# A change to a kernel

A Trainium2 kernel in raw Bass. Each change is traced through the code before it is run; then its result is given, and at the end why.

## The inputs

From the reference program:

~~~python
D_MODEL = 1024
BATCH = 1
SEQ = 256
DEPTH = 2
D_SSD = D_MODEL
SSD_HEADDIM = 64
SSD_HEADS = D_SSD // SSD_HEADDIM
SSD_GROUPS = 4
HEADS_PER_GROUP = SSD_HEADS // SSD_GROUPS
SSD_STATE = 128
CHUNK = 128
CONV_WIDTH = 3
CONV_XBC = D_SSD + 2 * SSD_GROUPS * SSD_STATE
D_SC = D_MODEL
SC_GROUPS = 16
D_MIX = D_SSD + D_SC
D_FF = ((8 * D_MODEL // 3 + 255) // 256) * 256
RMS_EPS = 1e-5
DT_MIN = 1e-3
DT_MAX = 1e-1
IN_COLS = D_SSD + CONV_XBC + 2 * SSD_HEADS + 3 * D_SC
SPLIT_POINTS = (D_SSD,
                D_SSD + CONV_XBC,
                D_SSD + CONV_XBC + SSD_HEADS,
                D_SSD + CONV_XBC + 2 * SSD_HEADS,
                D_SSD + CONV_XBC + 2 * SSD_HEADS + D_SC,
                D_SSD + CONV_XBC + 2 * SSD_HEADS + 2 * D_SC)
_first_inputs = first_inputs
_narrow_inputs = first_inputs
CONV_CH = D_MODEL // 2
CONV_WIDTH_2 = 31
DIFF_QK_DIM = 64
DIFF_V_DIM = 2 * DIFF_QK_DIM
DIFF_HEADS = D_MODEL // 256
MOBA_HEAD_DIM = 64
MOBA_TOPK = 3
def setup_inputs(seed=0):
    out = dict(first_inputs(seed))
    for name, value in second_inputs(seed + 1).items():
        if name != "x":
            out[name + "_2"] = value
    return out
def setup_inputs(seed=0):
    import zlib
    import numpy as np
    out = dict(_drawn_inputs(seed))
    spreads = {}
    factors = {'b_gate_2': 8.0,
     'conv_b_2': 8.0,
     'conv_ln_g_2': 199.419,
     'conv_ln_b_2': 200.0,
     'lam_q1_2': 6.345,
     'lam_k1_2': 8.0,
     'lam_q2_2': 7.489,
     'lam_k2_2': 200.0,
     'diff_subln_g_2': 200.0,
     'b_ff1_2': 7.892,
     'b_ff2_2': 2.874}
    for name, (base, spread) in spreads.items():
        noise = np.random.default_rng([zlib.crc32(name.encode()), seed]).standard_normal(out[name].shape)
        drawn = base * np.exp(spread * noise) if base else spread * noise
        out[name] = __import__('jax').numpy.asarray(drawn.astype(out[name].dtype))
    for name, factor in factors.items():
        out[name] = (out[name] * factor).astype(out[name].dtype)
    return out
~~~

## The kernel

This version passes the check below. Parts that the changes do not touch are left out, as marked.

~~~python
import math
from contextlib import ExitStack
import numpy as np
import concourse.bass as bass
from concourse import mybir
SEQ = 256
D = 1024
P = 128
DEPTH = 2
TOK = SEQ // P
EPS = 1e-5
HEADS = 16
# ... lines 13 to 20 left out
TAPS = 31
# ... lines 22 to 28 left out
RAW = 3
SPL = 2
RING = 4
# ... lines 32 to 81 left out
        self.engine, self.sem, self.n = engine, sem, 0
# ... lines 83 to 123 left out
    out += [("gate", w_in, 0, 8, 4096 + 256 * j, 256) for j in range(12)]
    out += [("diff", diff, 0, 4, 512 * j, 512) for j in range(2)]
    out += [("moba", moba, 0, 4, 512 * j, 512) for j in range(2)]
    out += [("conv", conv, 0, 4, 256 * j, 256) for j in range(4)]
    out += [("w_o", w_o, 4 * k, 4, 512 * half, 512) for k in range(2) for half in range(2)]
    return out, ff1, ff2
def columns(chunks, c):
# ... lines 131 to 139 stand in the diff
U2_WO = U2_OUT + 12
U2_FF = U2_WO + 4
U2 = U2_FF + FF2_PAIRS
N_ROW_DMAS = 6
N_FFN_ROW_DMAS = 3 + 4
N_SECOND_ROW_DMAS = 11 + 1 + 1
P1_LATE = P1["ffn_w"]
# ... lines 147 to 149 left out
UB2 = DEPTH * U1
# ... lines 151 to 160 left out
FIRST_BLOCK = FIRST_SCORES + 4
CONV_TILES = CONV_CH // P
def build(nc, a, consts, out):
# ... lines 164 to 166 left out
    with ExitStack() as ctx:
        def sb(name, shape, dt=f32, c=ctx):
            return c.enter_context(nc.sbuf_tensor(name, shape, dt))
        def sem(name):
            return ctx.enter_context(nc.semaphore(name))
# ... lines 172 to 193 left out
        tmp = [sb(f"pair{i}", [P, 2, SEQ]) for i in range(5)]
# ... lines 195 to 206 left out
        with ExitStack() as c1:
            xdt = sb("x_times_dt", [P, 2, TOK, D], c=c1)
            xbc = sb("xbc", [P, XBC_TILES, SEQ], c=c1)
            zz = sb("z_gate", [P, 8, SEQ], c=c1)
# ... lines 211 to 238 left out
        ring_banks = ctx.enter_context(nc.psum_tensor("ring_banks", [P, 4, 512], f32))
        ring = [ring_banks[:, i, :] for i in range(4)]
        def wide_bank(u, m):
            return ring[2 * (u % 2) + m]
        def wide_high(u):
            return ring_banks[:, 2 * (u % 2):2 * (u % 2) + 2, 0:SEQ]
        def wide_low(u):
            return ring_banks[:, 2 * (u % 2):2 * (u % 2) + 2, SEQ:2 * SEQ]
# ... lines 247 to 253 left out
        hi_done, w_ready, chunk_done, ring_free = sem("hi_done"), sem("w_ready"), sem("chunk_done"), sem("ring_free")
# ... lines 255 to 260 left out
        pc_ready, conv_mid, th_ready = sem("pc_ready"), sem("conv_mid"), sem("th_ready")
# ... lines 262 to 276 left out
        block_scales = sem("block_scales")
        halves_swapped = [sem(f"halves_swapped{i}") for i in range(2)]
        s_done, smax, e_done, p_done, pT_done, pt_copied, pv_done = (sem("s_done"), sem("smax"), sem("e_done"), sem("p_done"),
                                                                    sem("pT_done"), sem("pt_copied"), sem("pv_done"))
        ob_ready, osq, o_scaled, o_turned, o_hi, diff_ready = (sem("ob_ready"), sem("osq"), sem("o_scaled"), sem("o_turned"),
                                                              sem("o_hi"), sem("diff_ready"))
        m_hi, moba_ready = sem("m_hi"), sem("moba_ready")
# ... lines 284 to 289 stand in the diff
        waited = sem("waited")
        block = ctx.enter_context(nc.Block())
        def unit(x, t, half):
            return x[:, t, 512 * half:512 * half + 512]
        def K(name, n=128, off=0):
            return kc[:, KC[name] + off:KC[name] + off + n]
        def p1(name, i=0):
# ... lines 297 to 317 left out
        list1, up_w, down_w = chunks_first(a)
        list2, ff1_w, ff2_w = chunks_second(a)
        @block.sync
        def _(sp):
# ... lines 322 to 325 left out
            def load(c, cx, view, l, k0, nk, col, n):
                s = c % RAW
                sp.wait_ge(w_ready, (cx + c) * 2 + 2)
                sp.sem_inc(waited, 1)
# ... lines 330 to 336 left out
            def swap_halves(i, l):
                sp.wait_ge(act_read, l * 16 + (i + 5 if i < 4 else i + 7))
                sp.sem_inc(waited, 1)
# ... lines 340 to 343 left out
                sp.sem_inc(waited, 1)
# ... lines 345 to 352 left out
            for i, done in enumerate((first_half_loaded, raw_loaded[0])):
                dst = raw[:, 0:1, 1024 * i:1024 * (i + 1)].rearrange("p a (k n) -> p a k n", k=4)
                sp.dma_start(dst, list1[0][1][:, ds(0, 1), ds(4 * i, 4), ds(COL_XBC, 256)]).then_inc(done, 16)
            for l in range(DEPTH):
                cx = l * C1
                for c, (_, view, k0, nk, col, n) in enumerate(list1):
                    if c == ROW_SLOTS[0] + 2:
                        sp.wait_ge(sums_ready, l + 1)
                        sp.sem_inc(waited, 1)
                        for d in range(2):
                            sp.dma_start(row_store[l, d], sums[16 * d:16 * d + 16, d, :]).then_inc(sums_stored, 16)
                    if c == ROW_SLOTS[0] + 3:
                        sp.wait_ge(sums_stored, 32 * (l + 1))
                        sp.sem_inc(waited, 1)
                        load_head_rows(0, l)
                    if c - 6 in ROW_SLOTS[:-1]:
                        p = ROW_SLOTS.index(c - 6) + 1
                        sp.wait_ge(exp_ready, l * 16 + 2 * p)
                        sp.sem_inc(waited, 1)
# ... lines 372 to 403 left out
            for l in range(DEPTH):
                cx = l * C2 + CB2
                for c, (_, view, k0, nk, col, n) in enumerate(list2):
# ... lines 407 to 409 left out
                    if c == 29:
                        sp.wait_ge(s_done, l * 16 + 16)
                        sp.sem_inc(waited, 1)
                        scale_row(ln1_rows[:, 0, :], layer_of("ln1_g_2", l), ln1_rows_loaded)
                        scale_row(ln1_rows[:, 1, :], layer_of("ln1_b_2", l), ln1_rows_loaded)
                    if c == 31:
                        sp.wait_ge(pv_done, l * 12 + 12)
                        sp.sem_inc(waited, 1)
# ... lines 418 to 420 left out
                sp.sem_inc(waited, 1)
# ... lines 422 to 435 left out
        def _(pe):
# ... lines 437 to 446 left out
            def gemm(c, cx, u, ux, o, nk, n, xh, xl, x0=0):
                def target(m):
                    return o[m // 2][:, (m % 2) * SEQ:(m % 2 + 1) * SEQ]
                if u is not None:
                    pe.wait_ge(ring_free, ux + u + 1)
# ... lines 452 to 465 left out
            def gemm_paced(c, cx, freed, left, right, base):
                pe.wait_ge(ring_free, freed)
# ... lines 468 to 487 left out
            def gemm_wide(c, cx, freed, v):
                pe.wait_ge(ring_free, freed)
                for i in range(2):
                    high(c, cx, i)
                    for m in range(2):
                        for k in range(4 * i, 4 * i + 4):
                            wh, wl = tile(c, k * 256 + m * P)
                            add(wide_bank(v, m), wh, inputs[:, k, :, :].rearrange("p a t -> p (a t)"), k == 0)
                for i in range(2):
                    low(c, cx, i)
                    for m in range(2):
                        for k in range(4 * i, 4 * i + 4):
                            wh, wl = tile(c, k * 256 + m * P)
                            last = add(wide_bank(v, m)[:, 0:SEQ], wl, nh[:, k, :], False, k == 7)
                last.then_inc(chunk_done, 1)
# ... lines 503 to 544 left out
            def gemm_tokens(c, cx, u, ux, o):
                pe.wait_ge(ring_free, ux + u + 1)
# ... lines 547 to 652 left out
            def turn_params():
                pe.wait_ge(rows_loaded, 16 * N_ROW_DMAS)
                for i in range(DEPTH):
                    last = nc.tensor.transpose(ring[0][:, i * P:(i + 1) * P], prow[:, 3 * i, :], ident)
# ... lines 657 to 681 left out
            pe.sem_inc(chunk_done, SPL)
            pe.wait_ge(zero_ready, 2)
            keep_clock(22, ring[3])
            pe.wait_ge(ident_loaded, 16)
            for l in range(DEPTH):
                cx, ux = l * C1, l * U1
# ... lines 688 to 690 left out
                narrow_paced(0, cx, ux + 1, ring[0], l * 16)
# ... lines 692 to 748 left out
                def slot(c):
                    if c in PAIR_SLOTS:
                        heads(PAIR_SLOTS.index(c))
                    if c in SUM_SLOTS:
                        group_norm(SUM_SLOTS[c])
                    if c in SPREAD_SLOTS:
                        group_spread(SPREAD_SLOTS[c])
# ... lines 756 to 761 stand in the diff
                    if c == 5:
                        pe.wait_ge(dta_ready, l + 1)
                        pe.sem_inc(waited, 1)
                        for i in range(2):
                            for t in range(TOK):
                                k = 2 * i + t
                                last = nc.tensor.transpose(acc[0][:, k * 32:(k + 1) * 32], dta[:, i, t * P:(t + 1) * P],
                                                           kc[0:32, KC["ident"]:KC["ident"] + 32])
                        last.then_inc(dtT, 1)
                    if c == 6:
                        pe.wait_ge(dtok_ready, l + 1)
                        pe.wait_ge(const_loaded, 16)
                        pe.sem_inc(waited, 1)
# ... lines 775 to 786 left out
                assert u == U1_OUT
                for q in range(4):
                    half = q % 2
                    pe.wait_ge(ring_free, ux + u + 2 * half + 2)
                    pe.wait_ge(mixsc_ready, l * 4 + 2 + 2 * (q // 2))
                    gemm_out(25 + q, cx, ring[2 * half:2 * half + 2], 8 + 4 * (q // 2), q < 2, False)
                    slot(25 + q)
                for q in range(4):
                    half = q % 2
                    pe.wait_ge(mixssd_ready, l * 4 + 2 + 2 * (q // 2))
                    gemm_out(29 + q, cx, ring[2 * half:2 * half + 2], 4 * (q // 2), False, q >= 2, out_mid if q >= 2 else None)
# ... lines 798 to 803 left out
                gemm_wide(C1_FFN + 1, cx, ux + u + 2, u + 1)
                for j in range((FF_PAIRS - 1) // 2):
                    for i in range(2):
                        c, x = C1_FFN + 2 + 3 * i, cx + j * 6
                        v, y = U1_FFN + 2 + 2 * i, ux + j * 4
                        gemm_wide(c, x, y + v + 3, v)
                        if i == 1 and j == (FF_PAIRS - 1) // 2 - 1:
                            pe.wait_ge(ring_free, y + v + 4)
# ... lines 812 to 817 left out
                        else:
                            gemm_wide(c + 1, x, y + v + 4, v + 1)
                        down(c + 2, x, 2 * i, i == 0 and j == 0, l * FF_PAIRS + j * 2 + (i + 1))
                down_last(C1 - 1, cx, 0, l * FF_PAIRS + FF_PAIRS)
                keep_clock(10, ring[1])
            for l in range(DEPTH):
# ... lines 824 to 866 left out
                def attention(c):
                    m, late = divmod(c - FIRST_BLOCK, 2)
# ... lines 869 to 915 left out
                def branch(c, x0):
                    u = U2_OUT + 2 * (c - 28)
                    pe.wait_ge(ring_free, ux + u + (3 if c == 28 else 2))
# ... lines 919 to 936 left out
                for q in range(4):
                    half = q % 2
                    pe.wait_ge(ring_free, ux + (U2_WO + 2 * half + 2))
# ... lines 940 to 959 left out
        def _(pool):
# ... lines 961 to 1035 left out
            for l in range(DEPTH):
                spread_roots(4 * DEPTH + 2 * l, 8)
                spread_roots(4 * DEPTH + 2 * l + 1, TOK)
                for m in range(4):
                    pool.wait_ge(ring_free, l * U2 + (UB2 + U2_OUT + 4 + m + RING + 1))
# ... lines 1041 to 1048 left out
        def _(act):
            chain = Chain(act, act_chain)
            A = nc.scalar.activation
            def split_hi(c, cx, cr, n=1024, halves=(0, 1)):
                s, t = c % RAW, c % SPL
                if halves == (0,):
                    act.wait_ge(first_half_loaded, 16)
                else:
                    act.wait_ge(raw_loaded[s], cr * 16 + 16 * (c // RAW + 1))
                act.wait_ge(chunk_done, cx + (c + 1))
                for i in halves:
                    A(whi[:, t, i * n:(i + 1) * n], raw[:, s, i * n:(i + 1) * n], ACT.Copy).then_inc(hi_done, 1)
            def multiplied(c, cx):
                act.wait_ge(chunk_done, cx + (c + SPL + 1))
            def square_sum(t, half):
                A(unit(n_tok, t, half), unit(h, t, half), ACT.Square, accum_out=norm_small[:, half, t:t + 1]).then_inc(ss_ready, 1)
            def scale_first(r):
                act.wait_ge(rstd_ready, r - 2 * DEPTH)
                for half in range(2):
                    o, x, y = unit(n_tok, 0, half), unit(h, 0, half), norm_small[:, 3, 0:1]
                    A(o, x, ACT.Identity, bias=norm_small[:, 5, 0:1], scale=y).then_inc(n_first, 1)
# ... lines 1070 to 1079 left out
            def input_hi(r, weight):
                for i, k in enumerate(TRANSPOSED):
# ... lines 1082 to 1086 left out
                    A(nh[:, k, :], acc[k // 2][:, (k % 2) * SEQ:(k % 2 + 1) * SEQ], ACT.Copy, scale=p1(weight, k)).then_inc(n_hi, 1)
            def shifted_hi(r, gain, bias):
                for i, k in enumerate(TRANSPOSED):
# ... lines 1090 to 1092 left out
                    else:
# ... lines 1094 to 1096 left out
                        chain(A(y, acc[k // 2][:, (k % 2) * SEQ:(k % 2 + 1) * SEQ], ACT.Identity, bias=bias(k), scale=gain(k)))
                        chain.sync()
                    A(nh[:, k, :], y, ACT.Copy).then_inc(n_hi, 1)
            def second_params():
                act.wait_ge(pt_ready, 3)
                act.wait_ge(zero_ready, 3)
                for l in range(1, DEPTH):
                    off = 2 * (l - 1) * P + P2["ln2_g"]
                    chain(A(in_cols[:, l, :, :].rearrange("p a b -> p (a b)"), ring[3][:, off:off + 16], ACT.Copy))
                chain(A(in_cols[:, 0, 0, :], ring[3][:, 109:117], ACT.Copy))
                for l in range(DEPTH):
                    off = 2 * l * P
                    chain(A(pall2[:, l, 0:32], ring[3][:, off:off + 32], ACT.Copy, scale=0.5))
                    chain(A(pall2[:, l, 32:109], ring[3][:, off + 32:off + 109], ACT.Copy))
                    chain(A(pall2[:, l, 109:233], ring[3][:, off + P:off + P + 124], ACT.Copy, scale=0.5))
# ... lines 1112 to 1114 left out
            def load_in_col(l):
                A(in_col[:].rearrange("p a b -> p (a b)"), in_cols[:, ds(l, 1), :, :].rearrange("p l a b -> p (l a b)"), ACT.Copy).then_inc(in_col_ready, 1)
            for l in range(DEPTH):
                cx, cr, ux = l * C1, l * (C1 // RAW), l * U1
                A(pc1[:, 0:P1_LATE], pall1[:, ds(l, 1), 0:P1_LATE].rearrange("p a n -> p (a n)"), ACT.Copy).then_inc(pc_ready, 1)
                act.wait_ge(pc_ready, l * 2 + 1)
                input_hi(l * 2, "norm1")
                split_hi(1, cx, cr, columns(list1, 1))
                if l == 0:
                    act.wait_ge(pt_ready, 2)
                    for q in range(DEPTH):
                        for i in range(2):
                            off, n = P1_LATE + 88 * i, 88 + 2 * i
                            chain(A(pall1[:, q, off:off + n], acc[3][:, (2 * q + i) * P:(2 * q + i) * P + n], ACT.Copy))
# ... lines 1129 to 1132 left out
                act.sem_inc(waited, 1)
                A(pc1[:, P1_LATE:NP1], pall1[:, ds(l, 1), P1_LATE:NP1].rearrange("p a n -> p (a n)"), ACT.Copy).then_inc(pc_ready, 1)
                def half(b, m):
                    return b[:, m * SEQ:(m + 1) * SEQ]
                def pair(b):
                    return b[:, :].rearrange("p (m t) -> p m t", m=2)
                def drops(p, i):
# ... lines 1140 to 1144 left out
                    for e0, r0, n, k in ((0, 0, 256, 0), (256, 256, P, 2), (384, P, P, 1), (512, 256, 256, 3)):
                        e = h + (16 if k >= 2 else 0)
                        chain(A(decay[:, i, e0:e0 + n], head_rows[:, r0 // SEQ, i, r0 % SEQ:r0 % SEQ + n], ACT.Relu, bias=cs_tok[:, k, e:e + 1], scale=-1.0))
                def heads_exp(p, i):
                    chain.sync()
                    A(decay[:, i, :], decay[:, i, :], ACT.Exp, scale=-1.0).then_inc(exp_ready, 1)
# ... lines 1151 to 1153 left out
                def group_hi(g):
                    act.wait_ge(y3_ready, l * 4 + g + 1)
                    A(hidh[:, 2 * g:2 * g + 2, :], yb, ACT.Copy).then_inc(y_hi, 1)
                def late(c):
                    if c - 1 in ROW_SLOTS:
                        heads_exp(ROW_SLOTS.index(c - 1), 1)
                def extras(c):
                    if c == 5:
                        act.wait_ge(dtT, l + 1)
                        A(dtok[:].rearrange("p a b -> p (a b)"), acc[0][:, 0:128], ACT.Copy).then_inc(dtok_ready, 1)
                    if c == 6:
                        act.wait_ge(cs_done, l + 1)
                        A(sums, acc[2][0:32, :].rearrange("p (d t) -> p d t", d=2), ACT.Copy).then_inc(sums_ready, 1)
                    if c == 7:
                        act.wait_ge(sums_turned, l + 1)
                        A(diag[:, 2, :], acc[3][:, 0:128], ACT.Copy).then_inc(cs_ready, 1)
# ... lines 1170 to 1178 left out
                for c in range(9):
                    multiplied(c, cx)
# ... lines 1181 to 1187 left out
                    if c in (0, 8):
                        split_hi(c + 2, cx, cr)
                    for m in range(2):
                        k = 2 * q + m
                        last = A(xbc[:, k, :], half(ring[q % RING], m), ACT.Identity, bias=p1("xbc_b", k), scale=p1("xbc_w", 16 + k))
                    last.then_inc(conv_mid, 1)
                    if c < 8:
                        split_hi(c + 2 if c else 3, cx, cr)
                    act.wait_ge(ring_free, ux + (q + RING + 1))
                    A(tmp[4][:], xbc[:, 2 * q:2 * q + 2, :], ACT.Tanh).then_inc(th_ready, 1)
# ... lines 1198 to 1216 stand in the diff
                    extras(c)
                    late(c + 1)
                    split_hi(c + 3, cx, cr)
                    act.wait_ge(ring_free, ux + (u + RING + 2))
                    for m in range(2):
                        k = 2 * j + m
                        last = A(tmp[2][:, m, :], tmp[1][:, m, :], ACT.Copy, scale=p1("sc_w", 8 + k))
                    last.then_inc(sc_mid, 1)
                    extras(c + 1)
                    late(c + 2)
                    split_hi(c + 4, cx, cr)
                    act.wait_ge(pb_ready, l * 4 + j + 1)
                    A(hidh[:, 8 + 2 * j:10 + 2 * j, :], tmp[3][:], ACT.Copy).then_inc(mixsc_hi, 1)
                    extras(c + 2)
                for c in range(25, 33):
                    late(c)
                    if c < 32:
                        split_hi(c + 2, cx, cr)
                    extras(c)
                    if c >= 31:
                        half_ = c - 31
                        for t in range(TOK):
                            act.wait_ge(ring_free, ux + (U1_OUT + 2 * half_ + t + RING + 1))
                            square_sum(t, half_)
                input_hi(l * 2 + 1, "norm2")
                split_hi(34, cx, cr)
                act.wait_ge(pc_ready, l * 2 + 2)
                ffn_cols = pc1[:, P1["ffn_w"]:P1["ffn_w"] + 176].rearrange("p (a h t) -> p a h t", a=4, h=2)
                def ffn_pair(c, x, xr, u, y, gs, gx, closes=False):
                    n = l * (2 * FF_PAIRS - 1) + (gx + gs) * 2
                    f = fcol[:, gs % 2, :]
                    A(f.rearrange("p (a h t) -> p a h t", a=4, h=2), ffn_cols[:, :, :, ds(gx * 2 + 2 * gs, 2)], ACT.Copy).then_inc(fc_ready, 1)
                    act.wait_ge(fc_ready, l * FF_PAIRS + gx + (gs + 1))
                    def middle(side, b):
                        act.wait_ge(ring_free, y + (u + side + RING + 1))
                        for m in range(2):
                            k = 2 * side + m
                            last = A(tmp[side][:, m, :], b(m), ACT.Identity, bias=f[:, 12 + k:13 + k], scale=f[:, 4 + k:5 + k])
                        last.then_inc(conv_mid, 1)
                    def tanh():
                        act.wait_ge(taps_done, n + 1)
                        A(tmp[4][:], tmp[0][:], ACT.Tanh, scale=0.5).then_inc(th_ready, 1)
                    multiplied(c, x)
                    A(tmp[2][:], wide_low(u), ACT.Copy).then_inc(low_copied, 1)
                    split_hi(c + 2, x, xr)
                    middle(0, lambda m: tmp[2][:, m, :])
                    if closes:
                        tanh()
                        multiplied(c + 1, x)
                        for m in range(2):
                            k = 2 + m
                            last = A(tmp[1][:, m, :], half(wide_bank(u + 1, 0), m), ACT.Identity, bias=f[:, 12 + k:13 + k], scale=f[:, 4 + k:5 + k])
                        last.then_inc(conv_mid, 1)
                        split_hi(c + 3, x, xr)
                    else:
                        multiplied(c + 1, x)
                        A(tmp[3][:], wide_low(u + 1), ACT.Copy).then_inc(low_copied, 1)
                        split_hi(c + 3, x, xr)
                        tanh()
                        middle(1, lambda m: tmp[3][:, m, :])
                        if gx + gs:
                            split_hi(c + 4, x, xr)
                    act.wait_ge(prod_ready, l * FF_PAIRS + gx + (gs + 1))
                    t0 = 2 * (gs % 2)
                    A(hidh[:, t0:t0 + 2, :], tmp[1][:], ACT.Copy).then_inc(hid_hi, 1)
                ffn_pair(C1_FFN, cx, cr, U1_FFN, ux, 0, 0)
                for j in range((FF_PAIRS - 1) // 2):
                    for i in range(2):
                        x, xr, y = cx + j * 6, cr + j * 2, ux + j * 4
# ... lines 1286 to 1288 left out
                        if closes:
                            split_hi(c + 4, x, xr)
# ... lines 1291 to 1297 left out
                A(unit(n_tok, 0, 0), unit(h, 0, 0), ACT.Copy, scale=norm_small[:, 3, 0:1]).then_inc(n_first, 1)
                chain.restart()
            for l in range(DEPTH):
                cx, cr, ux = l * C2 + CB2, l * (C2 // RAW) + CB2 // RAW, l * U2 + UB2
                act.wait_ge(in_col_ready, l + 1)
                shifted_hi(l * 2 + 2 * DEPTH, lambda k: in_col[:, 0, k:k + 1], lambda k: in_col[:, 1, k:k + 1])
                split_hi(1, cx, cr)
                act.wait_ge(p_ready, 5)
                act.sem_inc(waited, 1)
                A(pc2[:], pall2[:, ds(l, 1), :].rearrange("p a n -> p (a n)"), ACT.Copy).then_inc(pc_ready, 1)
                act.wait_ge(pc_ready, l + (2 * DEPTH + 1))
                def exps(p):
                    for r in range(2):
                        act.wait_ge(smax, l * 16 + 2 * p + r + 1)
                        e = probs[r] if p < 4 else block_probs(2 * p - 4 + r)
                        for t, (lo, hi) in enumerate(spans):
                            k = 2 * r + t
                            last = A(e[:, lo:hi], e[:, lo:hi], ACT.Exp, bias=small[:, k:k + 1], scale=-1.0, accum_out=small[:, 8 + k:9 + k])
                        last.then_inc(e_done, 1)
                def scaled(m):
                    act.wait_ge(block_scales, l * 4 + m + 1)
                    for r in range(2):
                        e = block_probs(4 + 2 * m + r)
                        for t, (lo, hi) in enumerate(spans):
                            last = A(e[:, lo:hi], e[:, lo:hi], ACT.Copy, scale=small[:, 12 + 2 * r + t:13 + 2 * r + t])
                        last.then_inc(p_done, 1)
                def copy_pt(n, b=2):
# ... lines 1325 to 1327 left out
                    A(pt[:, n % 2, :], acc[b][:, 0:384], ACT.Copy).then_inc(pt_copied, 1)
# ... lines 1329 to 1333 left out
                def moba_hi(i):
                    act.wait_ge(pv_done, l * 12 + 6 + 2 * i)
                    A(hidh[:, 4 + i, :], acc[3][:, 0:SEQ], ACT.Copy).then_inc(m_hi, 1)
                def extras(c):
                    m, late = divmod(c - FIRST_BLOCK, 2)
# ... lines 1339 to 1359 left out
                for c in range(28):
                    kind, b = list2[c][0], ring[c % RING]
                    multiplied(c, cx)
                    if kind == "conv_a":
                        if c:
                            act.wait_ge(h_conv, l * 2 + 1)
                        A(tmp[2][:], pair(b), ACT.Copy).then_inc(act_read, 1)
                    elif kind == "conv_g":
                        A(tmp[3][:], pair(b), ACT.Tanh, scale=0.5).then_inc(act_read, 1)
                    elif kind == "qk":
# ... lines 1370 to 1372 left out
                        A(tmp[i % 2][:], pair(b), ACT.Copy).then_inc(act_read, 1)
                    elif kind == "v":
                        col = 256 * (c - 8) if c < 10 else 512 + 256 * (c - 14)
                        A(vtok[:, :, col:col + 256], b[:, :].rearrange("p (t n) -> p t n", t=2), ACT.Copy).then_inc(act_read, 1)
                    else:
                        k = 2 * (c - 16)
                        A(gates[:, k:k + 2, :], wide_low(c), ACT.Copy).then_inc(gate_low, 1)
                    split_hi(c + 2, cx, cr)
                    if c == 25:
                        for q in range(2):
                            act.wait_ge(o_turned, l * 2 + q + 1)
                            A(hidh[:, 2 * q:2 * q + 2, :], pair(acc[q]), ACT.Copy, scale=p2("subln")).then_inc(o_hi, 1)
                    if kind == "gate":
                        act.wait_ge(ring_free, ux + (c + RING + 1))
# ... lines 1387 to 1391 left out
                for t in range(TOK):
                    A(conv_normed[:, t, :], acc[t][:, :], ACT.Identity, bias=conv_shift[:, t:t + 1], scale=small[:, 24 + t:25 + t]).then_inc(conv_scaled, 1)
                split_hi(30, cx, cr)
                for q in range(2):
# ... lines 1396 to 1400 left out
                    A(tmp[3 + q][:], cacc[:, 2 * q:2 * q + 2, :], ACT.Tanh).then_inc(cth, 1)
                split_hi(31, cx, cr)
                for q in range(2):
                    act.wait_ge(cact, l * 2 + q + 1)
                    A(hidh[:, 8 + 2 * q:10 + 2 * q, :], cacc[:, 2 * q:2 * q + 2, :], ACT.Copy).then_inc(chi, 1)
                split_hi(32, cx, cr, columns(list2, 32))
                split_hi(33, cx, cr, columns(list2, 33))
                for q in range(4):
# ... lines 1409 to 1413 left out
                    A(hidh[:, 2 * q:2 * q + 2, :], macc[:, 2 * q:2 * q + 2, :], ACT.Copy, scale=0.5).then_inc(mp_hi, 1)
# ... lines 1415 to 1419 left out
                def ff_pair(c, x, xr, u, y, gs, gx):
# ... lines 1421 to 1428 left out
                    A(hidh[:, t0:t0 + 2, :], tmp[3][:], ACT.Copy).then_inc(hid_hi, 1)
# ... lines 1430 to 1447 left out
        def _(dve):
            V = nc.vector
            chain = Chain(dve, dve_chain)
            stt, ts, tt = V.scalar_tensor_tensor, V.tensor_scalar, V.tensor_tensor
            MUL, ADD, SUB = ALU.mult, ALU.add, ALU.subtract
# ... lines 1453 to 1467 left out
            def multiplied(c, cx):
                dve.wait_ge(chunk_done, cx + (c + SPL + 1))
            def half(b, m):
                return b[:, m * SEQ:(m + 1) * SEQ]
            def pair(b):
                return b[:, :].rearrange("p (m t) -> p m t", m=2)
            def both(x):
                return x.unsqueeze(1).to_broadcast([P, 2, SEQ])
            def ask_roots(sums, n, scale):
                ts(small[:, 16:16 + n], sums, scale, EPS, MUL, ADD).then_inc(spread_var, 1)
            def root(r, t, centred):
                v, y = norm_small[:, 2, t:t + 1], norm_small[:, 3, t:t + 1]
                if centred:
# ... lines 1481 to 1484 left out
                    ts(v, mean_var[:, t, 1:2], EPS, None, ADD).then_inc(var_ready, 1)
                else:
# ... lines 1487 to 1489 left out
                    stt(out=v, in0=norm_small[:, 1, t:t + 1], scalar=1.0 / D, in1=v, op0=MUL, op1=ADD).then_inc(var_ready, 1)
                yield
                if t == 0 and centred:
                    dve.wait_ge(root_ready, r * 2 + 1)
                    stt(out=norm_small[:, 5, 0:1], in0=mean_var[:, 0, 0:1], scalar=-1.0, in1=y, op0=MUL, op1=MUL).then_inc(rstd_ready, 1)
# ... lines 1495 to 1533 left out
            def shifted_lo(r, gain, bias, rest=None):
# ... lines 1535 to 1540 left out
                for i in range(0, 8, 2):
# ... lines 1542 to 1545 left out
                    ts(y(i), half(acc[k // 2], k % 2), gain(k), bias(k), MUL, ADD).then_inc(n_fp, 1)
# ... lines 1547 to 1558 left out
            dve.sem_inc(w_ready, 2 * RAW)
            dve.sem_inc(ring_free, RING)
# ... lines 1561 to 1583 left out
            for l in range(DEPTH):
                ts(pall1[:, l, 0:64], ring[0][:, l * P:l * P + 64], 0.5, None, MUL).then_inc(p_ready, 1)
                V.tensor_copy(pall1[:, l, 64:P1_LATE], ring[0][:, l * P + 64:l * P + P1_LATE]).then_inc(p_ready, 1)
            split_lo(0, 0, halves=(0,))
            chain.restart()
            for l in range(DEPTH):
                cx, ux = l * C1, l * U1
                dve.wait_ge(pc_ready, l * 2 + 1)
                input_lo(l * 2, "norm1")
                split_lo(1, cx, n=columns(list1, 1))
                def outer_taps(dst, b, w, read):
                    for m in range(2):
                        chain(stt(out=dst(m)[:, 1:SEQ], in0=b(m)[:, 0:SEQ - 1], scalar=w(0, m), in1=dst(m)[:, 1:SEQ], op0=MUL, op1=ADD))
                    for m in range(2):
                        chain.sync(chain.n if m else chain.n - 1)
                        last = stt(out=dst(m)[:, 0:SEQ - 1], in0=b(m)[:, 1:SEQ], scalar=w(2, m), in1=dst(m)[:, 0:SEQ - 1], op0=MUL, op1=ADD)
# ... lines 1600 to 1617 left out
                def group_gate(g):
# ... lines 1619 to 1621 left out
                    for m in range(2):
                        k = 2 * g + m
                        chain(stt(out=yb[:, m, :], in0=xbc[:, k, :], scalar=p1("d_skip", k), in1=half(acc[2 + g % 2], m), op0=MUL, op1=ADD))
                    chain.sync()
                    stt(out=yb, in0=yb, scalar=0.5, in1=zz[:, 2 * g:2 * g + 2, :], op0=MUL, op1=MUL).then_inc(y2_ready, 1)
# ... lines 1627 to 1629 left out
                def group_scale(g):
                    dve.wait_ge(gbc, l * 4 + g + 1)
                    for m in range(2):
                        k = 2 * g + m
                        last = stt(out=yb[:, m, :], in0=yb[:, m, :], scalar=p1("ssd_norm", k), in1=acc[2 + g % 2][:, 0:SEQ], op0=MUL, op1=MUL)
# ... lines 1635 to 1640 left out
                def late(c):
                    if c - 1 in ROW_SLOTS:
                        for i in range(2):
                            heads_decayed(ROW_SLOTS.index(c - 1), i)
# ... lines 1645 to 1665 left out
                for c in range(9):
                    multiplied(c, cx)
                    if c == DT_CHUNK:
                        dve.wait_ge(pc_ready, l * 2 + 2)
                        chain(ts(x, acc[0][0:32, 0:SEQ], pc1[0:32, P1["dt_bias"]:P1["dt_bias"] + 1], None, ADD))
                        chain.sync()
                        stt(out=u_, in0=x, scalar=-1.0, in1=x, op0=MUL, op1=ALU.min).then_inc(dt_dve, 1)
                        dve.wait_ge(dt_act, l * 2 + 1)
                        ts(w, u_, 1.0, None, ADD).then_inc(dt_dve, 1)
# ... lines 1675 to 1679 left out
                    outer_taps(lambda m: xbc[:, 2 * q + m, :], lambda m: half(ring[q % RING], m),
                               lambda tap, m: p1("xbc_w", 16 * tap + 2 * q + m), ring_free)
                    if c < 8:
                        split_lo(c + 2 if c else 3, cx)
                    if c == DT_CHUNK + 1:
                        dve.wait_ge(den_ready, l * 2 + 1)
                        V.reciprocal(dta[:, 0, :], dta[:, 0, :]).then_inc(den_ready, 1)
                    dve.wait_ge(th_ready, l * 23 + q + 1)
                    y = xbc[:, 2 * q:2 * q + 2, :]
                    stt(out=y, in0=tmp[4][:], scalar=1.0, in1=y, op0=ADD, op1=MUL).then_inc(xbc_ready, 1)
# ... lines 1690 to 1710 stand in the diff
                    dve.wait_ge(sc_mid, l * 8 + 2 * j + 2)
                    outer_taps(lambda m: tmp[2][:, m, :], lambda m: tmp[1][:, m, :], lambda tap, m: p1("sc_w", 8 * tap + 2 * j + m), None)
                    extras(c + 1)
                    multiplied(c + 2, cx)
                    chain.sync()
                    if j:
                        dve.wait_ge(mixsc_ready, l * 4 + j)
                    tt(tmp[3][:], tmp[2][:], pair(ring[(u + 2) % RING]), MUL).then_inc(pb_ready, 1)
                    dve.wait_ge(pb_ready, l * 4 + j + 1)
                    dve.sem_inc(ring_free, 1)
                    late(c + 2)
# ... lines 1722 to 1725 left out
                for c in range(25, 33):
                    if c >= 31:
                        half_ = c - 31
                        for t in range(TOK):
                            if t == 0:
                                dve.wait_ge(out_mid, l * 2 + (half_ + 1))
                            else:
                                multiplied(c, cx)
                            x = unit(h, t, half_)
                            tt(x, x, ring[2 * half_ + t][:, :], ADD).then_inc(ring_free, 1)
# ... lines 1736 to 1739 left out
                    late(c)
# ... lines 1741 to 1746 left out
                def ffn_pair(c, x, u, y, gs, gx, closes=False):
                    f = fcol[:, gs % 2, :]
                    n = l * (2 * FF_PAIRS - 1) + (gx + gs) * 2
                    def parts_added(side):
                        b = tmp[2 + side]
                        dve.wait_ge(low_copied, n + side + 1)
                        tt(b[:], wide_high(u + side), b[:], ADD).then_inc(ring_free, 1)
                    def taps(side, b, read=taps_done):
                        dve.wait_ge(ring_free, y + (u + side + RING + (1 if read is taps_done else 0)))
# ... lines 1756 to 1758 left out
                    def gate():
                        dve.wait_ge(th_ready, l * 23 + gx + (gs + 13))
                        chain(stt(out=tmp[0][:], in0=tmp[4][:], scalar=1.0, in1=tmp[0][:], op0=ADD, op1=MUL))
# ... lines 1762 to 1764 left out
                    if closes:
                        gate()
                        multiplied(c + 1, x)
                        taps(1, lambda m: half(wide_bank(u + 1, 0), m), ring_free)
                        dve.wait_ge(ring_free, y + (u + RING + 2))
# ... lines 1770 to 1776 left out
                    stt(out=tmp[1][:], in0=tmp[0][:], scalar=0.5, in1=tmp[1][:], op0=MUL, op1=MUL).then_inc(prod_ready, 1)
                    if closes:
                        split_lo(c + 3, x, halves=(0,))
                    elif gx + gs:
# ... lines 1781 to 1797 left out
                for q in range(4):
# ... lines 1799 to 1801 left out
                    else:
                        multiplied(C1 - 1, cx)
                    x = unit(h, t, half_)
                    tt(x, x, acc[2 * half_ + t][:, :], ADD).then_inc(h_added, 1)
# ... lines 1806 to 1808 left out
                dve.sem_inc(ring_free, U1 - U1_FFN - 2 * FF_PAIRS)
# ... lines 1810 to 1812 left out
            for l in range(DEPTH):
# ... lines 1814 to 1819 left out
                dve.sem_inc(waited, 1)
# ... lines 1821 to 1825 left out
                def taps():
                    last = [0] * CONV_TILES
                    early = [(i, k) for i in range(EARLY_TAPS) for k in range(2)]
                    late = [(i, k) for i in range(TAPS) for k in range(CONV_TILES) if (i, k) not in early]
# ... lines 1830 to 1843 left out
                def masked(p):
# ... lines 1845 to 1849 left out
                    for r in range(2):
                        dve.wait_ge(s_done, l * 16 + 2 * p + r + 1)
                        dve.sem_inc(waited, 1)
# ... lines 1853 to 1878 left out
                def probabilities(c):
                    m, late = divmod(c - FIRST_BLOCK, 2)
# ... lines 1881 to 1896 left out
                def extras(c):
                    m, late = divmod(c - FIRST_BLOCK, 2)
# ... lines 1899 to 1912 left out
                for c in range(28):
                    kind, b = list2[c][0], ring[c % RING]
                    if kind == "gate":
                        k = 2 * (c - 16)
                        dve.wait_ge(gate_low, l * 12 + c - 15)
                        tt(gates[:, k:k + 2, :], wide_high(c), gates[:, k:k + 2, :], ADD).then_inc(ring_free, 1)
                    else:
                        dve.wait_ge(act_read, l * 16 + c + 1)
                    if kind == "qk":
                        i = c - 4 if c < 8 else c - 6
                        tt(qk[:, 2 * i:2 * i + 2, :], pair(b), both(K("cos", SEQ)), MUL).then_inc(ring_free, 1)
                    elif kind != "gate":
                        dve.sem_inc(ring_free, 1)
                    if kind == "conv_g":
                        j = c // 2
                        stt(out=hpad[:, 2 * j:2 * j + 2, TAPS - 1:], in0=tmp[3][:], scalar=1.0, in1=tmp[2][:], op0=ADD, op1=MUL).then_inc(h_conv, 1)
# ... lines 1929 to 1950 left out
                    if 5 <= c <= 8 or 11 <= c <= 14:
# ... lines 1952 to 1959 left out
                        tt(x, x, y, ADD).then_inc(qk_ready, 1)
                    extras(c)
                def gate_product(c, m):
# ... lines 1963 to 1968 left out
                    stt(out=o, in0=g, scalar=1.0, in1=pair(ring[u % RING]), op0=ADD, op1=MUL).then_inc(ring_free, 1)
# ... lines 1970 to 1976 left out
                stt(out=conv_shift, in0=conv_mean_var[:, :, 0], scalar=-1.0, in1=small[:, 24:26], op0=MUL, op1=MUL).then_inc(conv_shifted, 1)
                gated(28)
                for q in range(2):
                    x = cacc[:, 2 * q:2 * q + 2, :]
                    dve.wait_ge(cth, l * 2 + q + 1)
                    stt(out=x, in0=tmp[3 + q][:], scalar=1.0, in1=x, op0=ADD, op1=MUL).then_inc(cact, 1)
# ... lines 1983 to 1991 left out
                def gate_sum(q):
# ... lines 1993 to 1995 left out
                    stt(out=tmp[q % 2][:], in0=gates[:, 2 * q:2 * q + 2, :], scalar=1.0, in1=pair(ring[u % RING]), op0=ADD, op1=MUL).then_inc(ring_free, 1)
                    dve.wait_ge(ring_free, ux + (u + RING + 1))
                    tt(x, x, tmp[q % 2][:], ADD).then_inc(mp_ready, 1)
                def gate_sum_lo(q):
                    x = macc[:, 2 * q:2 * q + 2, :]
                    dve.wait_ge(mp_hi, l * 4 + q + 1)
                    stt(out=hidl[:, 2 * q:2 * q + 2, :], in0=x, scalar=0.5, in1=hidh[:, 2 * q:2 * q + 2, :].bitcast(f32), op0=MUL, op1=SUB).then_inc(mp_split, 1)
# ... lines 2003 to 2014 left out
                for c in range(36, 40):
                    if c >= 38:
                        half_ = c - 38
                        for t in range(TOK):
# ... lines 2019 to 2023 left out
                            tt(x, x, ring[2 * half_ + t][:, :], ADD).then_inc(ring_free, 1)
                            if c == 39 and t == 1:
                                steps(first, 1)
                            dve.wait_ge(ring_free, ux + (U2_WO + 2 * half_ + t + RING + 1))
# ... lines 2028 to 2032 left out
                    if c == 36:
                        dve.wait_ge(ln1_rows_loaded, l * 48 + 48)
                        dve.sem_inc(waited, 1)
# ... lines 2036 to 2041 left out
                def ff_pair(c, x, u, y, gs, gx, hx, ends=False):
                    t = tmp[gs % 3]
                    dve.wait_ge(low_copied, DEPTH * (2 * FF_PAIRS - 1) + l * FF2_PAIRS + gx + gs + 1)
                    tt(t[:], wide_high(u + gx), t[:], ADD).then_inc(ring_free, 1)
                    dve.wait_ge(ring_free, y + (u + RING + 1))
                    stt(out=tmp[3][:], in0=t[:], scalar=0.0, in1=t[:], op0=ALU.max, op1=MUL).then_inc(squared, 1)
# ... lines 2048 to 2076 left out
                for q in range(4):
# ... lines 2078 to 2083 left out
                    tt(x, x, acc[2 * half_ + t][:, :], ADD).then_inc(h_added, 1)
# ... lines 2085 to 2097 left out
            def negated_mean(t):
                dve.wait_ge(h_added, 8 * DEPTH - 4 + 2 * t + 2)
                ts(mean_var[:, t, 0:1], stats[:, t, 0, 0:1], stats[:, t, 1, 0:1], -1.0 / D, ADD, MUL).then_inc(last_mean, 1)
# ... lines 2101 to 2104 left out
            def shifted(t, half_, n):
                x, r = unit(h, t, half_), slice(512 * half_, 512 * half_ + 512)
                chain.sync(n)
                stt(out=x, in0=unit(n_tok, t, half_), scalar=norm_small[:, 3, t:t + 1], in1=scale_rows[:, 1, r], op0=MUL, op1=ADD).then_inc(out_ready, 1)
# ... lines 2109 to 2149 left out
~~~

## The check

Each version is built for the chip and then run in the instruction-level simulator with its race detector on. The run must end, and the outputs must be finite and agree with the reference within bounds. A version can fail by a data race, a semaphore race, a deadlock, NaN or inf, wrong values, a read of memory that it has not written, or a refusal by the build. The simulator fills memory that was never written with NaN and refuses most reads of bytes that still belong to an earlier tile.

## Change 1, to the kernel above

~~~diff
--- before.py
+++ after.py
@@ -131,9 +131,11 @@
     return chunks[c][3] * chunks[c][5] // 2
 C1_FFN = 33
 C1 = C1_FFN + 3 * FF_PAIRS
-U1_OUT = 24
+U1_Z = 8
+U1_SC = U1_Z + 8
+U1_OUT = U1_SC + 12
 U1_FFN = U1_OUT + 4
-U1 = 52
+U1 = 56
 C2_FF = 40
 C2 = C2_FF + 2 * FF2_PAIRS
 U2_OUT = 28
@@ -284,6 +286,7 @@
         conv_done, conv_turned, conv_shifted, conv_scaled, conv_back, cth, cact, chi, conv_ready = [sem(n) for n in (
             "conv_done", "conv_turned", "conv_shifted", "conv_scaled", "conv_back", "cth", "cact", "chi", "conv_ready")]
         mp_ready, mp_hi, mp_split = sem("mp_ready"), sem("mp_hi"), sem("mp_split")
+        z_low, z_added, z_ready = sem("z_low_copied"), sem("z_added"), sem("z_ready")
         sums_ready, sums_turned, sums_stored, head_rows_loaded = sem("sums_ready"), sem("sums_turned"), sem("sums_stored"), sem("head_rows_loaded")
         pool_chain, pool_added = sem("pool_chain"), sem("pool_added")
         last_mean, stored = sem("last_mean"), sem("stored")
@@ -756,6 +759,9 @@
                 for c in range(1, 25):
                     if c == DT_CHUNK:
                         gemm(c, cx, None, ux, [acc[0]], 8, 128, nh, nl)
+                    elif list1[c][0] == "z":
+                        gemm_wide(c, cx, ux + u + 2, u // 2)
+                        u += 2
                     else:
                         gemm(c, cx, u, ux, [ring[u % RING]], 8, 256, nh, nl)
                         u += 1
@@ -1198,19 +1204,25 @@
                     extras(c)
                 for q in range(4):
                     c = 9 + q
-                    u = 8 + q
+                    u = U1_Z + 2 * q
                     multiplied(c, cx)
+                    if l or q >= 2:
+                        act.wait_ge(z_ready, l * 4 + max(0, q - 1))
+                    A(tmp[q % 2][:], wide_low(u // 2), ACT.Copy).then_inc(z_low, 1)
+                    late(c)
+                    split_hi(c + 2, cx, cr)
+                    act.wait_ge(z_added, l * 4 + q + 1)
                     if q:
-                        act.wait_ge(ring_free, ux + (u + RING))
+                        act.wait_ge(z_ready, l * 4 + q)
                     else:
                         act.wait_ge(xbc_ready, l * 8 + 8)
-                    A(tmp[4][:], pair(ring[u % RING]), ACT.Tanh, scale=0.5).then_inc(th_ready, 1)
-                    late(c)
-                    split_hi(c + 2, cx, cr)
+                    A(tmp[4][:], tmp[q % 2][:], ACT.Tanh, scale=0.5).then_inc(th_ready, 1)
                     extras(c)
                 for j in range(4):
-                    c, u = 13 + 3 * j, 12 + 3 * j
+                    c, u = 13 + 3 * j, U1_SC + 3 * j
                     multiplied(c, cx)
+                    if j == 0:
+                        act.wait_ge(z_ready, l * 4 + 3)
                     A(tmp[0][:], pair(ring[u % RING]), ACT.Copy).then_inc(sc_mid, 1)
                     late(c)
                     split_hi(c + 2, cx, cr)
@@ -1690,21 +1702,27 @@
                     extras(c)
                 for q in range(4):
                     c = 9 + q
-                    u = 8 + q
-                    multiplied(c, cx)
-                    dve.wait_ge(th_ready, l * 23 + u + 1)
-                    stt(out=zz[:, 2 * q:2 * q + 2, :], in0=tmp[4][:], scalar=1.0, in1=pair(ring[u % RING]), op0=ADD, op1=MUL).then_inc(ring_free, 1)
+                    u = U1_Z + 2 * q
+                    z = tmp[q % 2][:]
+                    dve.wait_ge(z_low, l * 4 + q + 1)
+                    tt(z, wide_high(u // 2), z, ADD).then_inc(z_added, 1)
+                    dve.wait_ge(z_added, l * 4 + q + 1)
+                    dve.sem_inc(ring_free, 2)
                     late(c)
                     split_lo(c + 2, cx)
+                    dve.wait_ge(th_ready, l * 23 + q + 9)
+                    stt(out=zz[:, 2 * q:2 * q + 2, :], in0=tmp[4][:], scalar=1.0, in1=z, op0=ADD, op1=MUL).then_inc(z_ready, 1)
                     extras(c)
                 for j in range(4):
-                    c, u = 13 + 3 * j, 12 + 3 * j
+                    c, u = 13 + 3 * j, U1_SC + 3 * j
                     dve.wait_ge(sc_mid, l * 8 + 2 * j + 1)
                     dve.sem_inc(ring_free, 1)
                     late(c)
                     split_lo(c + 2, cx)
                     extras(c)
                     multiplied(c + 1, cx)
+                    if j == 0:
+                        dve.wait_ge(z_ready, l * 4 + 4)
                     tt(tmp[1][:], tmp[0][:], pair(ring[(u + 1) % RING]), MUL).then_inc(ring_free, 1)
                     late(c + 1)
                     split_lo(c + 3, cx)
~~~

### Trace

1. The diff, in order.
   - Constants: `U1_Z` = 8, `U1_SC` = 16, `U1_OUT` 24→28, `U1_FFN` 28→32, `U1` 52→56. This moves the `ring_free` bases and `UB2` (104→112).
   - Three semaphores are added: `z_low`, `z_added`, `z_ready`.
   - PE: z chunks (9 to 12) use `gemm_wide`, two banks each, with `u += 2`.
   - ACT: copies `wide_low` into `tmp[q % 2]`, then `late` and `split_hi`, then takes tanh from that tile. There is a `z_ready` wait at j == 0 of the sc loop.
   - DVE: adds `wide_high` in place, frees two units, later writes `zz` and increments `z_ready`. There is a `z_ready` wait before the first `tmp[1]` write of the sc loop.

2. Unit totals. Chunks 0 to 8 hold one dt chunk with no unit, so the xbc units are 0 to 7. z takes 8 to 15 and sc takes 16 to 27, so u reaches 28, matching `assert u == U1_OUT`. Out takes 28 to 31. FFN starts at 32 with 2*11 = 22 units, ending at 54. `dve.sem_inc(ring_free, U1 - U1_FFN - 2 * FF_PAIRS)` gives 56-32-22 = 2, the same as 52-28-22. The label test `list1[c][0] == "z"` depends on a left-out list line; a wrong label would trip the assert.

3. Does any bank index shift? `ring[u % RING]` for sc now starts at 16%4 = 0, where before it was 12%4 = 0. Out starts at 28%4 = 0. FFN uses `2 * (u % 2)`, and 32 and 28 are both even. `U1` and `UB2` are multiples of 4 before and after. No later phase changes banks.

4. Which banks does z use? `gemm_wide(c, cx, ux + u + 2, u // 2)`: u=8 gives v=4, banks 0,1; u=10 gives v=5, banks 2,3; u=12 gives 0,1; u=14 gives 2,3. These equal u%4 and (u+1)%4. ACT and DVE use `wide_low(u // 2)` and `wide_high(u // 2)` with the same u, so they name the same banks.

5. Is a bank overwritten before it is read? `ring_free` starts at 4.
   - c=9 waits 10: units 4 and 5 freed, since 4+6 = 10.
   - c=10 waits 12: all eight xbc units freed.
   - c=11 waits 14: 12 plus the 2 of q=0. c=12 waits 16.
   - c=13 waits 17, with increments going 16→18; it is met only by the q=2 increment, which frees banks 0,1.
   - c=14 waits 18. c=15 (u=18) waits 19, met at 20 after q=3.
   - First out chunks wait ux+30: 4 plus 26 units, so units 24 and 25 are free.
   Each wait covers the bank's last user. For l=1 every number grows by 56, the real sum of the increments.

6. Is the free itself ordered after both readers? ACT's copy increments `z_low`; DVE waits `z_low`, then `tt(z, wide_high(u // 2), z, ADD)`, then waits `z_added` before `dve.sem_inc(ring_free, 2)`. A sequencer increment behind an engine instruction would not signal completion alone, but the wait is there. ACT and DVE read the same two banks, which the Trainium skill's PSUM page calls a collision even for two reads at once; `z_low` keeps them apart. PE then comes after `ring_free`. This closes for all four q.

7. Is the arithmetic complete? `gemm_wide` sends wh against `inputs` with two SEQ halves into 512 columns, then wl against `nh` into 0:SEQ. High plus low is therefore wh·nh + wl·nh + wh·nl, the split product used by FFN through the same views. The first matmul has k == 0 as start; the low pass uses False and covers columns already written. The bank holds 512 fp32, exactly full. Chunk 9's inputs were already consumed by the `gemm(..., nh, nl)` calls of chunks 1 to 8 in PE order, so both halves exist. `chunk_done` still gains one per chunk.

8. Tile `tmp[q % 2]`: can ACT overwrite it early?
   - l=0, q=0 and 1 have no wait. Among the printed lines nothing in layer 0's first phase touches `tmp[0]` or `tmp[1]` before; dt temporaries are in left-out lines, and `dta` is consumed by slot 5 anyway.
   - q=2 waits `z_ready` 1, the stt of q=0 on `tmp[0]`. q=3 waits 2, the stt of q=1 on `tmp[1]`.
   - l=1: q=0 and q=1 wait 4, q=2 waits 5, q=3 waits 6.
   The layer-0 FFN's reads of `tmp[0]` and `tmp[1]` feed the down product, `h_added` and the next norm, before chunk 9 of layer 1 can exist.

9. Same-engine read after write. DVE's in-place sum is read again by its stt. The Trainium skill's VectorE page says the pipeline drain does not make that safe. DVE waits `z_added` first, and then also `th_ready`. ACT's tanh reads the sum after `z_added` l*4+q+1. All closed.

10. `tmp[4]`. For q=0 ACT waits `xbc_ready` l*8+8, the last xbc reader. For q=1..3 it waits `z_ready` l*4+q, the stt of q-1. DVE waits `th_ready` l*23+q+9: 8 xbc tanhs, then q+1. FFN's `gx + (gs + 13)` still follows 8+4, and 8+4+11 = 23.

11. Hand-over to sc. ACT writes `tmp[0]` at j=0 after `z_ready` l*4+3, covering q=0 and q=2. DVE writes `tmp[1]` after `z_ready` l*4+4, covering q=3. ACT's `ring_free` wait at j=0 is ux+16+6 = 22: 20 after z, then units 16 and 17. It now names the `tmp[1]` product exactly as before.

12. `zz` readers. `group_gate` reads `zz` on DVE, with its leading lines left out. Before, q-1 was known done at `th_ready` for q; it still is. After c=12 DVE's knowledge of q=2 comes from the same th chain, and q=3 now comes by the `z_ready` 4 wait within c=14. Previously q=3 came by ACT's `ring_free` wait in the same sc trip, passed through `sc_mid`. The new point is no later. `late(c)` moves ahead of the stt, but it calls `heads_decayed`, not the gate.

13. Can the tighter lookahead deadlock? PE chunk 11 needs DVE's q=0 free, issued after `extras(8)`. Chunk 11 already needed `split_lo(11)`, which stands after that free in the same trip. The same holds for 12 with q=1 and 13 with q=2. ACT's `z_added` wait comes after `late(c)` and `split_hi(c + 2)`, so DVE's `late` and `split_lo` are fed; DVE signals `z_added` before either. Besides `z_added`, the tanh needs only the previous stt, which DVE issues before `extras(c-1)`. No cycle appears.

14. Semaphore order and legality. All printed `ring_free` increments stay on DVE. The xbc ones precede the z increments through ACT's `ring_free` wait and `th_ready`. `z_low` has one producer, ACT; `z_added` and `z_ready` have only DVE. The tt has one PSUM input, the stt two SBUF inputs at partition 0, and the outputs are SBUF. No tensor is added, only three semaphores; the present total cannot be formed.

15. Weighing. No fault was found. The riskiest new access is ACT's copy into `tmp[q % 2]`, closed by `act.wait_ge(z_ready, l * 4 + max(0, q - 1))` for reuse and by the sc-loop waits at its end. What remains is left-out lines: the "z" label, any tile aliasing `tmp[0]` or `tmp[1]`, and the waits in `group_gate`. The forecast is a pass.

Verdict before the run: it passes the check (chance of passing: 84 in 100).

### Result

The version passed the check.

## Why change 1 passed

A near version failed with a data race:

~~~text
RaceCondition: Single-core race (core 0)
WRITE(pair1) without proper synchronization with prior op READ(pair1) which is DVE instruction #129, but this WRITE is only synchronized with DVE instructions through #128.
Prior Instruction I-16489 : DVE TensorScalarPtr wait:S[th_ready]>=12 out=[dt.float32@z_gate_set+1536:[[2048, 128], [1, 512]]] in=[dt.float32@pair4_set:[[512, 128], [1, 512]], 1, dt.float32@pair1_set:[[512, 128], [1, 512]]] op0=AluOpType.add reverse0=False op1=AluOpType.mult reverse1=False apply_transpose=False is_tensor_scalar_addr=False is_scalar_tensor_tensor=True is_tensor_tensor_scan=False negate_second_output=False  update:S[z_ready]++1
[cut]
~~~

From that version to this one:

~~~diff
--- before.py
+++ after.py
@@ -1222,4 +1222,6 @@
                     c, u = 13 + 3 * j, U1_SC + 3 * j
                     multiplied(c, cx)
+                    if j == 0:
+                        act.wait_ge(z_ready, l * 4 + 3)
                     A(tmp[0][:], pair(ring[u % RING]), ACT.Copy).then_inc(sc_mid, 1)
                     late(c)
@@ -1720,4 +1722,6 @@
                     extras(c)
                     multiplied(c + 1, cx)
+                    if j == 0:
+                        dve.wait_ge(z_ready, l * 4 + 4)
                     tt(tmp[1][:], tmp[0][:], pair(ring[(u + 1) % RING]), MUL).then_inc(ring_free, 1)
                     late(c + 1)
~~~

The easiest place to break was the hand-over from z to sc. `tmp[1]` used to be free during z. Now z chunk 3 keeps its sum there until `stt(out=zz[...], in0=tmp[4][:], scalar=1.0, in1=z, ...)` reads it, and the next DVE writer is `tt(tmp[1][:], tmp[0][:], ...)` at j = 0.

`dve.wait_ge(z_ready, l * 4 + 4)` orders them. The four z products give exactly four increments per layer.

The near version lacked that wait. The prior read in its message waits `th_ready` >= 12 and writes `z_gate_set+1536`, so it is layer 0, q = 3 (2·3·256 = 1536), reading `pair1`. The writer is not printed; it is likely the j = 0 product, the next printed write of that tile. Its other waits do not cover that product: `sc_mid` carries ACT's knowledge, and of `z_ready` ACT had waited only for 3, the q = 2 product.

The message supplies the rule: a write needs synchronization with the prior read even when both are on DVE. The skill's VectorE page likewise says the drain does not make a same-engine read-after-write safe; for this write-after-read it states no measurement.

The other added wait, `act.wait_ge(z_ready, l * 4 + 3)`, repeats what ACT already waited for before its q = 3 tanh, so the printed code does not need it for `tmp[0]`.

On a chip. No chip run of this version is shown, and a pass in the simulator leaves that open.

The trace in hindsight. The forecast was right. Step 11 decided it: it names the q = 3 product as the reader of `tmp[1]` and `z_ready` l*4+4 as its cover. The recounts hold: units 8 to 15 for z, 28 before out, 22 for FFN, leftover 2; `ring_free` waits 10, 12, 14, 16, 17, 18, 19; 23 tanhs per layer. The pass settles, for the simulator, the doubts over the "z" label, aliases of `tmp[0]` and `tmp[1]`, and the head of `group_gate`. Steps 2, 8 and 12 rested partly on left-out lines for these, as did step 13 for the PE's unseen head work.

To carry over. When a change makes a scratch tile live longer, find the tile's next writer, on the same engine too, and check that one of its waits covers the last read of the old use, counted to the last trip.
